# A change to a kernel

A Trainium2 kernel in raw Bass for eight cores. Each change is traced through the code before it is run; then its result is given, and at the end why.

## The inputs

From the reference program:

~~~python
D_MODEL = 2048
BATCH = 8
SEQ = 2048
DEPTH = 1
HEAD_DIM = 128
N_Q_HEADS = 8
N_KV_HEADS = 2
Q_GROUP = N_Q_HEADS // N_KV_HEADS
ATTN_WIDTH = N_Q_HEADS * HEAD_DIM
KV_WIDTH = N_KV_HEADS * HEAD_DIM
WINDOW = 128
BLOCK = 128
ROPE_THETA = 10000.0
CONV_WIDTH = D_MODEL // 2
CONV_K = 3
N_BRANCH = 2
N_MEM = 256
MEM_HEADS = 4
MEM_HEAD_DIM = 128
MEM_WIDTH = MEM_HEADS * MEM_HEAD_DIM
D_FF = -(-8 * D_MODEL // (3 * 256)) * 256
RMS_EPS = 1e-6
NEG_INF = -1e30
IN_SIZES = (ATTN_WIDTH, KV_WIDTH, KV_WIDTH, CONV_WIDTH, CONV_WIDTH, CONV_WIDTH, N_BRANCH * D_MODEL)
IN_WIDTH = sum(IN_SIZES)
IN_SPLITS = tuple(int(i) for i in np.cumsum(IN_SIZES)[:-1])
kernel_name = "hybrid_gated_swa_shortconv_encoder"
def setup_inputs(seed: int = 0) -> dict:
    key = jax.random.key(seed)
    ks = jax.random.split(key, 24)
    f32 = jnp.float32
    def w(k, shape, fan_in):
        return jax.random.normal(k, shape, f32) * (fan_in ** -0.5)
    def gain(k, shape):
        return 1.0 + 0.02 * jax.random.normal(k, shape, f32)
    L = DEPTH
    return {
        "x": jax.random.normal(ks[0], (BATCH, SEQ, D_MODEL), f32),
        "mem": jax.random.normal(ks[1], (BATCH, N_MEM, D_MODEL), f32),
        "g_mix": gain(ks[2], (L, D_MODEL)),
        "w_in": w(ks[3], (L, D_MODEL, IN_WIDTH), D_MODEL),
        "sink": 0.5 * jax.random.normal(ks[4], (L, N_Q_HEADS), f32),
        "conv_w": w(ks[5], (L, CONV_K, CONV_WIDTH), CONV_K),
        "b_gate": 0.1 * jax.random.normal(ks[6], (L, N_BRANCH * D_MODEL), f32),
        "w_attn_out": w(ks[7], (L, ATTN_WIDTH, D_MODEL), ATTN_WIDTH),
        "w_conv_out": w(ks[8], (L, CONV_WIDTH, D_MODEL), CONV_WIDTH),
        "w_o": w(ks[9], (L, D_MODEL, D_MODEL), D_MODEL),
        "g_cross": gain(ks[10], (L, D_MODEL)),
        "g_mem": gain(ks[11], (L, D_MODEL)),
        "w_cq": w(ks[12], (L, D_MODEL, MEM_WIDTH), D_MODEL),
        "w_ckv": w(ks[13], (L, D_MODEL, 2 * MEM_WIDTH), D_MODEL),
        "w_co": w(ks[14], (L, MEM_WIDTH, D_MODEL), MEM_WIDTH),
        "g_ffn": gain(ks[15], (L, D_MODEL)),
        "w_gate": w(ks[16], (L, D_MODEL, D_FF), D_MODEL),
        "w_up": w(ks[17], (L, D_MODEL, D_FF), D_MODEL),
        "w_down": w(ks[18], (L, D_FF, D_MODEL), D_FF),
        "g_final": gain(ks[19], (D_MODEL,)),
    }
~~~

## The kernel

This version passes the check below. Parts that the changes do not touch are left out, as marked.

~~~python
import numpy as np
from contextlib import ExitStack
import concourse.bass as bass
import concourse.mybir as mybir
from concourse.bass_utils import run_bass_kernel_spmd
F32 = mybir.dt.float32
BF16 = mybir.dt.bfloat16
ALU = mybir.AluOpType
AF = mybir.ActivationFunctionType
AX = mybir.AxisListType
P = 128
D = 2048
S = 2048
T = 1024
NT = S // T
HW = 512
# ... lines 17 to 19 left out
FGROUPS = (6, 6, 8, 8, 8, 8)
HALF_MAX = max(FGROUPS) // 2
LASTG = len(FGROUPS) - 1
# ... lines 23 to 60 left out
        self.nc, self.es, self.known = nc, es, known
        self.sems, self.count, self.at = {}, {}, {}
        self.bank, self.emptied, self.before = {}, {}, {}
# ... lines 64 to 68 left out
    def tick(self, name, key, by):
        self.count[name] = self.count.get(name, 0) + by
        assert key not in self.at, key
        self.at[key] = (name, self.count[name])
        return self.sem(name), by
# ... lines 74 to 78 left out
    def wait_ge(self, *key):
        found = self.board.event(key)
        if found is None:
            return
        name, value = found
        if self.met.get(name, 0) < value:
            self.met[name] = value
            self.e.wait_ge(self.board.sem(name), value)
    def tick(self, *key, empties=None):
        if empties is not None:
            self.board.emptied.setdefault(empties, []).append(key)
        return self.board.tick(self.name + " " + key[0], key, 1)
# ... lines 91 to 98 left out
        self.owners, self.slot, self.before, self.after, self.prev = owners, [], [], [], []
# ... lines 100 to 119 left out
        self.tail, self.final = queue, begun
# ... lines 121 to 134 left out
PAIR = [(c, hf) for c in range(16) for hf in range(2)]
OUT = [(c, hf) for i in range(8) for c, hf in ((2 * i, 0), (2 * i + 1, 1), (2 * i, 1), (2 * i + 1, 0))]
# ... lines 137 to 144 stand in the diff
FINAL_RING = SquareRing([(hf, "dve") for c, hf in PAIR], 2)
def ffn_units():
    lst = []
    for fg, nb in enumerate(FGROUPS):
# ... lines 149 to 160 left out
def blocks_of(unit):
    kind, fg, i = unit
    if kind == "o":
        return 2 * i, 2 * i + 1
    if kind in ("ga", "gc", "ac"):
        return i, i + 8
    return FSTART[fg] + i, FSTART[fg] + i + FGROUPS[fg] // 2
# ... lines 168 to 176 left out
    it, kind, fg, i, q = quad
# ... lines 178 to 183 left out
    it, kind, fg, i, q = quad
    if kind in ("gate", "ga", "gc"):
# ... lines 186 to 196 left out
class Memory:
    def __init__(self, arena, ps, size):
# ... lines 199 to 222 left out
        kv = self.alloc(16384)
# ... lines 224 to 229 left out
        self.hT = self.buf(BF16, (2, 16, HW))
# ... lines 231 to 237 left out
        self.xring = [self.view(x + 8192 + 2048 * i, F32, (HW,)) for i in range(6)]
        self.rstdM = self.view(x + 16384, F32, (NMEM,))
        self.rstd = self.view(x + 20480, F32, (2, HW))
# ... lines 241 to 243 left out
        self.sg = self.view(c_lo, F32, (4, HW))
# ... lines 245 to 247 left out
        self.xT = self.view(r, F32, (2, 16, HW))
# ... lines 249 to 252 left out
        self.ycT = self.view(r + 32768, BF16, (8, T))
# ... lines 254 to 257 left out
        self.branch = [self.view(r + 49152, F32, (4, HW)), self.view(r + 57344, F32, (4, HW))]
        self.attnX = [self.view(r + 16384 + 4096 * x, BF16, (4, 4, 128)) for x in range(3)]
        self.convX = [self.view(r + 28672, BF16, (4, HW))] + [self.view(c_lo + 4096 * x, BF16, (4, HW)) for x in range(2)]
# ... lines 261 to 263 left out
        self.mT = self.view(q, BF16, (2, 16, HW))
# ... lines 265 to 273 left out
        self.Ec = self.view(q + 8192, F32, (2, 4, NMEM))
        self.Pc = self.view(q + 16384, BF16, (2, 4, NMEM))
# ... lines 276 to 283 stand in the diff
        mT, ycT, yX = self.mT, self.ycT, self.convX
        att = self.qT
        h_ops = {"M1": hT[:, 0, 0:8, :], "M2": hT[:, 0, 8:16, :], "M3": hT[:, 1, 8:16, :], "M5": hT[:, 1, 0:8, :],
                 "M7": hX[:, 0, :, :], "M6": hX[:, 1, :, :], "M4": hX[:, 2, :, :]}
# ... lines 288 to 297 left out
    def alloc(self, nbytes):
        lo = self.top
# ... lines 300 to 302 left out
    def view(self, lo, dt, shape):
        n = int(np.prod(shape))
        a = self.arena[:, lo // 2: lo // 2 + n * DT_SIZE[dt] // 2]
        if dt != BF16:
            a = a.bitcast(dt)
        if len(shape) == 2:
            a = a.rearrange("p (a b) -> p a b", b=shape[1])
        elif len(shape) == 3:
            a = a.rearrange("p (a b c) -> p a b c", b=shape[1], c=shape[2])
        return a
    def buf(self, dt, shape):
        return self.view(self.alloc(int(np.prod(shape)) * DT_SIZE[dt]), dt, shape)
    def bank(self, i):
        return self.ps[:, i * 512:(i + 1) * 512]
    def gain(self, gi, c):
        return self.small[:, 64 + 16 * gi + c:65 + 16 * gi + c]
    def acc_of(self, owner, name):
        hf, eng = owner
# ... lines 321 to 324 left out
        it, kind, fg, i, q = quad
        op = self.ops["ac%d" % q if kind == "ac" else kind][name]
        return op[:, :, k, :] if kind == "ac" and q == 0 else op[:, k, :]
    def quad_weights(self, b, quad):
        it, kind, fg, i, q = quad
        unit = (kind, fg, i)
        ws = self.wsum[:, unit_no(it, unit) % 2, :, :]
        if kind == "down":
            w = self.wb[:, b.piece_at[(it, "down", fg, 2 * i + q)] % NBUF, :]
            n = 64 * FGROUPS[fg]
            a11, a12, a21, a22 = [w[:, n * x:n * (x + 1)] for x in range(4)]
            s1, s2, s4 = [ws[:, x, 512 * q:512 * q + n] for x in range(3)]
        else:
            p1, p2 = [self.wb[:, b.piece_at[(it, kind, j)] % NBUF, :] for j in blocks_of(unit)]
            n = 512 if kind == "ac" else 1024
            lo = 1024 * q
            a11, a12, a21, a22 = p1[:, lo:lo + n], p1[:, lo + n:lo + 2 * n], p2[:, lo:lo + n], p2[:, lo + n:lo + 2 * n]
            s1, s2, s4 = [ws[:, x, 512 * q:512 * q + n] for x in range(3)]
        return {"M1": a11, "M2": a12, "M3": s4, "M4": a22, "M5": s1, "M6": s2, "M7": a21}
    def branch_weights(self, b, it, unit):
        ws = self.wsum[:, unit_no(it, unit) % 2, :, :]
# ... lines 346 to 348 left out
def tensor_program(b, m, pe):
# ... lines 350 to 361 left out
        b.bank[key] = i
# ... lines 363 to 366 left out
    def weights(*key):
        n = len(b.pieces)
        b.pieces.append(key)
        pe.wait_ge("w", n)
        return m.wb[:, n % NBUF, :]
# ... lines 372 to 374 left out
    def reserve(*key):
        i = n_taken[0] % 8
        n_taken[0] += 1
        b.before[key] = holder[i]
        holder[i] = key
        b.bank[key] = i
# ... lines 381 to 386 left out
    def project(keys, w, rhs, ready, KC=16, k0=0, N=HW):
# ... lines 388 to 405 left out
    def token_sums(key, parts, n=HW):
        out = take(*key)
        for i, (a, ready) in enumerate(parts):
            pe.wait_ge(*ready)
            mm = e.matmul(out[:, 0:n], m.onesF, a, start=i == 0, stop=i == len(parts) - 1)
        mm.then_inc(*made(*key))
# ... lines 412 to 418 left out
    def ring_parts(name, it, ring, hf):
        return [(m.acc_of(o, name), ("sum", name, it, ring.final[o])) for o in sorted(ring.final) if o[0] == hf]
# ... lines 421 to 501 left out
    def qkv_next():
        for g in range(2):
            w = columns_of("in", 8 + g)
            for hf in range(2):
                lo = 128 if hf == 0 else 0
# ... lines 507 to 512 left out
        for hf in range(2):
# ... lines 514 to 566 left out
    def gate_pairs(it, stage, pairs, ready, together, between):
        groups = []
# ... lines 569 to 581 stand in the diff
                pe.wait_ge(ready, it, hf, k)
                mm = e.matmul(bank, w[:, k, :], m.hT[:, hf, k, :], start=k == 0, stop=k == 15)
                if k == 7 and tell and j == ws[-1][1]:
# ... lines 585 to 590 stand in the diff
            for q in quads_of(unit):
                piece(it, "down", fg, 2 * i + q)
        else:
            for j in blocks_of(unit):
                piece(it, kind, j)
                b.pieces[-1] = {"ga": ("in", 36 + j), "gc": ("in", 52 + j)}.get(kind, (kind, j))
        for name in STEPS:
# ... lines 598 to 603 stand in the diff
            project(both("ya", it, c), w, lambda i, k: m.qT[k // 4][:, 4 * i:4 * i + 4, k % 4, :], lambda i, k: ("attn", it, 15), KC=8)
        for c, w in zip((c1, c2), ws):
            project(both("yc", it, c), w, lambda i, k: m.ycT[:, k, i * HW:(i + 1) * HW], lambda i, k: ("ycT", it, k, i), KC=8, k0=8)
            spent()
        gate_pairs(it, "mix", [[("ga", c, ("in", 36 + c)) for c in (c1, c2)], [("gc", c, ("in", 52 + c)) for c in (c1, c2)]], "hn", False, None)
        for unit in MIX_UNITS:
            run(it, unit)
    def out_proj(it):
        c1, c2 = blocks_of(("o", 0, 0))
        ws = [columns_of("o", c) for c in (c1, c2)]
# ... lines 614 to 627 left out
    def cross(it):
# ... lines 629 to 653 left out
        def value(u):
# ... lines 655 to 659 left out
                mm = e.matmul(out, m.Vm[:, j, h * 128:(h + 1) * 128], m.PTc[:, u % 2, j, :], start=j == 0, stop=j == 1)
            mm.then_inc(*made("cv", it, u))
        def outputs(hf, q):
            for c in range(4 * q, 4 * q + 4):
                out = take("co", it, hf, c)
                for k in range(4):
                    pe.wait_ge("oc", it, 4 * hf + k)
                    mm = e.matmul(out, wc[q][:, c % 4, k * 128:(k + 1) * 128], m.qcT[:, k, hf, :], start=k == 0, stop=k == 3)
                mm.then_inc(*made("co", it, hf, c))
            if hf == 1:
                spent()
        for t in range(12):
# ... lines 672 to 684 left out
            if t >= 8:
                outputs(0, t - 8)
        for q in range(4):
            outputs(1, q)
            if q == 1:
                token_sums(("RX", it, 0), ring_parts("co", it, CO_RING, 0))
    def step(quad, name):
        it, kind, fg, i, q = quad
        w = m.quad_weights(b, quad)[name].rearrange("p (k c) -> p k c", c=128)
        n = {"down": FGROUPS[fg] // 2, "ac": 4}.get(kind, 8)
        p1, p2 = [b.piece_at[(it, kind, fg, 2 * i + q) if kind == "down" else (it, kind, j)] for j in blocks_of((kind, fg, i))]
# ... lines 696 to 698 left out
        elif name == "M5":
            pe.wait_ge("ws", *quad, 1)
# ... lines 701 to 728 left out
        half = 1 if name in ("M3", "M5") else 0
# ... lines 730 to 758 left out
    def ffn(it):
# ... lines 760 to 763 left out
        half = FGROUPS[LASTG] // 2
# ... lines 765 to 786 left out
    for it in range(NT):
# ... lines 788 to 796 left out
def vector_program(b, m, dve):
    e = dve.e
    ropes = [0]
    def product(*key, bank=None):
        dve.wait_ge("mm", *key)
        return m.bank(b.bank[(bank,) + key[1:] if bank else key])
# ... lines 803 to 812 left out
            e.tensor_tensor(a, a, slots[ring.slot[i]], ALU.add).then_inc(*dve.tick("sum", name, it, i))
# ... lines 814 to 859 left out
        e.scalar_tensor_tensor(o, o, m.gain(3, c), r, ALU.mult, ALU.mult).then_inc(*dve.tick("final", it, hf, c))
    def q_ropes(it, h):
        for hf in range(2):
# ... lines 863 to 906 left out
    def qkv_next():
# ... lines 908 to 914 left out
        for hf in range(2):
            dve.wait_ge("rstd", 1, "mix", hf)
            scale_tables(1, hf, hf * HW, HW, m.rstd[:, hf, :])
        for g in range(2):
            for hf in range(2):
                lo = 128 if hf == 0 else 0
# ... lines 921 to 929 left out
    def conv(it):
# ... lines 931 to 937 left out
        for hf in range(2):
# ... lines 939 to 943 left out
        for j in range(8):
# ... lines 945 to 962 left out
                e.tensor_copy(m.usave[:, j:j + 1], u[:, T:T + 1]).then_inc(*dve.tick("border", it, j))
# ... lines 964 to 966 left out
                e.tensor_copy(u[:, 0:1], m.usave[:, j:j + 1]).then_inc(*dve.tick("border", it, j))
# ... lines 968 to 972 left out
            for hf in range(2):
                t = slice(hf * HW, (hf + 1) * HW)
                dve.wait_ge("conv", it, j, hf)
                e.tensor_tensor(m.ycT[:, j, t], product("b", it, j, hf), ca[:, t], ALU.mult).then_inc(*dve.tick("ycT", it, j, hf, empties=("b", it, j, hf)))
            if it == 0 and j < 4:
                dve.wait_ge("rstd", 0, "mem")
                e.tensor_tensor(m.KmT[:, j, :], product("m", j)[:, 0:NMEM], m.rstdM, ALU.mult).then_inc(*dve.tick("Km", j, empties=("m", j)))
            attend(it, s0 + 3 * j + 2)
    def residual(name, it, key, hf, c):
# ... lines 982 to 992 stand in the diff
            if u == 0:
                dve.wait_ge("mm", "M4", *quad_keys(it, OUT_UNITS[-1])[0])
            e.tensor_copy(m.qcT[:, h, hf, :], product("cq", it, u)).then_inc(*dve.tick("qc", it, u, empties=("cq", it, u)))
        def value(u):
            e.tensor_copy(m.qcT[:, u % 4, u // 4, :], product("cv", it, u)).then_inc(*dve.tick("oc", it, u, empties=("cv", it, u)))
# ... lines 998 to 1006 left out
        def scores(u):
# ... lines 1008 to 1012 left out
            e.tensor_tensor(m.st_ng[:, s4, :], m.st_mx[:, s4, :], m.rq[:, 1, 4 * hf:4 * hf + 4], ALU.mult).then_inc(*dve.tick("cneg", it, u))
        def outputs(hf, q):
            for c in range(4 * q, 4 * q + 4):
# ... lines 1016 to 1024 stand in the diff
            if t == 1:
# ... lines 1026 to 1028 left out
                e.tensor_scalar(m.rq[:, 1, :], m.rq[:, 0, :], -1.0, None, ALU.mult).then_inc(*dve.tick("rqneg", it))
# ... lines 1030 to 1040 left out
    def weight_sums(it, unit, x):
        kind, fg, i = unit
        for quad in quad_keys(it, unit)[0:1] if kind == "ac" else quad_keys(it, unit):
            w = m.branch_weights(b, it, unit) if kind == "ac" else m.quad_weights(b, quad)
            p1, p2 = [b.piece_at[(it, kind, fg, 2 * i + quad[4]) if kind == "down" else (it, kind, j)] for j in blocks_of(unit)]
            a11, a12, a21, a22, s1, s2, s4 = [w[name] for name in ("M1", "M2", "M7", "M4", "M5", "M6", "M3")]
# ... lines 1047 to 1055 left out
                e.tensor_tensor(s1, a21, a22, ALU.add).then_inc(*dve.tick("ws", *quad, 1))
# ... lines 1057 to 1059 left out
                e.tensor_tensor(s2, s1, a11, ALU.subtract).then_inc(*dve.tick("ws", *quad, 2))
            elif x == 3:
                dve.wait_ge("ws", *quad, 1)
                e.tensor_tensor(a21, a11, a21, ALU.subtract).then_inc(*dve.tick("ws", *quad, 3))
            else:
                dve.wait_ge("ws", *quad, 2)
                e.tensor_tensor(s4, a12, s2, ALU.subtract).then_inc(*dve.tick("ws", *quad, 4))
            if kind == "ac":
                b.at[("ws",) + quad[0:4] + (1, x)] = b.at[("ws",) + quad + (x,)]
    def token_block_sums(stage, it, x, blocks, b11_b21, b12_b22, ready):
        for k2 in blocks:
            k = slice(2 * k2, 2 * k2 + 2)
            k_hi = slice(8 + 2 * k2, 10 + 2 * k2)
            lo, hi, X = b11_b21, b12_b22, m.hX
# ... lines 1074 to 1099 left out
    def attention_sums(it):
        g0, g1 = m.qTf[:, 0, :, :], m.qTf[:, 1, :, :]
        t1, t2 = slice(0, 4), slice(4, 8)
# ... lines 1103 to 1105 left out
        e.tensor_tensor(t3, g1[:, t2, :], g0[:, t2, :], ALU.subtract).then_inc(*dve.tick("yS", it, 0, 3))
        dve.wait_ge("yS", it, 0, 3)
        e.tensor_tensor(g0[:, t2, :], g0[:, t2, :], g0[:, t1, :], ALU.subtract).then_inc(*dve.tick("yS", it, 0, 1))
        dve.wait_ge("yS", it, 0, 1)
        e.tensor_tensor(s2, g1[:, t2, :], g0[:, t2, :], ALU.subtract).then_inc(*dve.tick("yS", it, 0, 2))
        dve.wait_ge("yS", it, 0, 2)
        e.tensor_tensor(s4, g1[:, t1, :], s2, ALU.subtract).then_inc(*dve.tick("yS", it, 0, 4))
    def a_sums(it, fg, k, x):
# ... lines 1114 to 1122 left out
        elif x == 2:
            dve.wait_ge("aS", it, fg, 1, k)
            e.tensor_tensor(a[:, 4, k, :], a[:, 3, k, :], a[:, 1, k, :], ALU.subtract).then_inc(*dve.tick("aS", it, fg, 2, k))
        else:
            dve.wait_ge("a21", it, fg, k)
            dve.wait_ge("aS", it, fg, 2, k)
            e.tensor_tensor(a[:, 5, k, :], a[:, 2, k, :], a[:, 4, k, :], ALU.subtract).then_inc(*dve.tick("aS", it, fg, 4, k))
    def seed2(quad):
        for emptied in b.known.emptied[b.known.before[("C",) + quad]] if b.known else ():
            dve.wait_ge(*emptied)
# ... lines 1133 to 1138 stand in the diff
        dst = v5
        bank = product("M7", *quad, bank="B")
        if kind == "gate":
            dst = m.sg[:, 3, :]
            pfg, pi = (fg, i - 1) if i else (fg - 1, FGROUPS[fg - 1] // 2 - 1)
            dve.wait_ge("a22", it, pfg, pi)
        elif kind in ("ga", "gc"):
            dst = m.branch[kind == "gc"][:, 3, :]
            dve.wait_ge("mT", it, 1, blocks_of(("ac", 0, i - 1))[1])
# ... lines 1148 to 1153 left out
        it, kind, fg, i, q = quad
# ... lines 1155 to 1159 left out
        it, kind, fg, i, q = quad
# ... lines 1161 to 1176 left out
    def seven_products(it, unit, after):
        kind, fg, i = unit
# ... lines 1179 to 1184 left out
        if kind in ("gate", "ga", "gc"):
            seed2(quad)
            if kind == "gate" and (fg, i) == (0, 1):
                first_ups(it, 1)
# ... lines 1189 to 1194 stand in the diff
                for x in (3, 1, 2, 4):
                    a_sums(it, 0, 0, x)
# ... lines 1197 to 1202 stand in the diff
            c22(quad)
            weights_of_next(1, 2)
            gate_times_up(it, fg, i, 1, "a12", product("M3", *quad, bank="C"), ("C",) + quad)
            if fg != LASTG:
# ... lines 1207 to 1212 left out
        elif kind == "ac":
            for quad in keys:
                seed2(quad)
            for quad in keys:
                gated_branch(quad, "M2", "A", 0)
# ... lines 1218 to 1228 stand in the diff
                add_to_x(quad, "M2", "A", 0, 0)
            for quad in keys:
# ... lines 1231 to 1241 left out
    def first_branches(it, hf, q):
        for x, c in enumerate(blocks_of(("ac", 0, 0))):
            kind = ("ga", "gc")[q]
            place = 2 * x + hf
            y = m.branch[q][:, place, :]
            key = ("plain", it, kind, c, hf)
            dve.wait_ge("y out", it, q, place)
            dve.wait_ge("sig", it, q, 0, place)
# ... lines 1250 to 1261 stand in the diff
        first = MIX_UNITS[0]
        weight_sums(it, first, 1)
# ... lines 1264 to 1274 left out
        for n, (c, hf) in enumerate([(c, hf) for c in blocks_of(("o", 0, 0)) for hf in range(2)]):
# ... lines 1276 to 1286 left out
    def first_ups(it, hf):
        for x, j in enumerate(blocks_of(("up", 0, 0))):
            place = 2 * x + hf
# ... lines 1290 to 1294 left out
    def last_add(it, hf, c):
        key = ("last", it, c, hf)
        x = m.xT[:, hf, c, :]
        bank = product(*key)
        dve.wait_ge(*added_before(it, LASTG, hf, c))
# ... lines 1300 to 1307 stand in the diff
        first = FFN_UNITS[0]
        weight_sums(it, first, 1)
        h_sums("ffn", it, 2)
# ... lines 1311 to 1314 left out
        if it + 1 < NT:
            for c in range(16):
                for hf in range(2):
                    last_add(it, hf, c)
# ... lines 1319 to 1324 stand in the diff
            add_squares("final", it, FINAL_RING, FINAL_RING.tail, m.sqf)
        else:
            for hf in range(2):
                for c in range(16):
# ... lines 1329 to 1331 left out
                    if hf == 1 and c >= 1:
                        dve.wait_ge("rstd", it, "fin", 0)
# ... lines 1334 to 1339 left out
    for it in range(NT):
# ... lines 1341 to 1349 left out
def scalar_program(b, m, act):
    e = act.e
    def product(*key, bank=None):
        act.wait_ge("mm", *key)
        return m.bank(b.bank[(bank,) + key[1:] if bank else key])
# ... lines 1355 to 1362 left out
    def rsqrt(key, dst, src, bias, *event):
        act.wait_ge("eps")
        e.activation(dst, src, AF.Ln, bias=m.epsb, scale=1.0 / D).then_inc(*act.tick("ln", *event, empties=key))
        act.wait_ge("ln", *event)
        if bias is None:
            e.activation(dst, dst, AF.Exp, scale=-0.5).then_inc(*act.tick(*event))
        else:
            e.activation(dst, dst, AF.Exp, bias=bias, scale=-0.5).then_inc(*act.tick(*event))
# ... lines 1371 to 1448 left out
    def qkv_next():
        done = [0]
        def finals(n):
            for i in range(done[0], done[0] + n):
                if i % 2:
                    hf, c = i // 16, i % 16
                    o = m.xT[:, hf, c, :]
                    act.wait_ge("x3", 0, LASTG, hf, c)
                    e.activation(o, o, AF.Copy, scale=m.gain(3, c)).then_inc(*act.tick("fin gain", 0, hf, c))
            done[0] += n
        for hf in range(2):
            rsqrt(("R", 1, hf), m.rstd[:, hf, :], product("R", 1, hf), None, "rstd", 1, "mix", hf)
# ... lines 1461 to 1466 stand in the diff
            e.activation(m.kT[:, g, 896:1152], m.kKeep[:, g, :], AF.Copy).then_inc(*act.tick("k back", g))
# ... lines 1468 to 1497 left out
    def mix(it):
        if it == 0:
            for i in range(2):
# ... lines 1501 to 1503 left out
                e.activation(m.vKeep[i], m.Vt[:, 7 + i, :], AF.Copy).then_inc(*act.tick("V kept", i))
            for part in (1, 2):
# ... lines 1506 to 1511 stand in the diff
                    place = 2 * x + hf
                    bank = product(kind, it, c, hf)
                    act.wait_ge("cu", it, 7, 1)
                    e.activation(m.branch[q][:, place, :], bank, AF.Copy).then_inc(*act.tick("y out", it, q, place, empties=(kind, it, c, hf)))
        for hf in range(2):
# ... lines 1517 to 1526 left out
        it, kind, fg, i, _ = quad
        hf, c = place % 2, blocks_of(("ac", 0, i - 1))[place // 2]
# ... lines 1529 to 1531 left out
    def out_proj(it):
        def item(n):
# ... lines 1534 to 1536 left out
            if n == 0:
                for quad in quad_keys(it, MIX_UNITS[-2]):
                    act.wait_ge("mm", "M4", *quad)
            e.activation(m.hT[:, hf, c, :], x, AF.Copy, scale=m.gain(1, c)).then_inc(*act.tick("h2", it, hf, c))
# ... lines 1541 to 1544 left out
            seven_products(it, unit)
# ... lines 1546 to 1552 stand in the diff
                act.wait_ge("mm", "cv", it, u - 2)
            e.activation(m.PTc[:, u % 2, :, :].rearrange("p a b -> p (a b)"), product("ct", it, u).bitcast(BF16), AF.Copy).then_inc(
                *act.tick("ptc", it, u, empties=("ct", it, u)))
        def scores(u):
            hf, s4 = u // 4, u % 4
            act.wait_ge("cneg", it, u)
            for n in range(4):
# ... lines 1560 to 1562 left out
                e.activation(m.Ec[:, u % 2, n, :], product("cs", it, u, n // 2)[:, o:o + NMEM], AF.Exp, bias=m.st_ng[:, s4, n:n + 1],
                             scale=m.rq[:, 0, 4 * hf + n:4 * hf + n + 1], accum_out=m.st_l[:, s4, n:n + 1]).then_inc(
                    *act.tick("ec", it, u, n, empties=("cs", it, u, n // 2) if n % 2 else None))
        def outputs(hf, q):
            if hf == 1 and q == 2:
                scale_of_h3(it, 0)
            for c in range(4 * q, 4 * q + 4):
# ... lines 1570 to 1578 stand in the diff
                    rsqrt(("xr", it, hf), m.rq[:, 0, 4 * hf:4 * hf + 4], product("xr", it, hf)[:, 0:4], m.lnS, "rq", it, hf)
# ... lines 1580 to 1588 left out
        for emptied in b.known.emptied[b.known.before[("B",) + quad]] if b.known else ():
            act.wait_ge(*emptied)
        bank = product("M1", *quad, bank="A")
        e.activation(m.bank(b.bank[("B",) + quad]), bank, AF.Copy).then_inc(*act.tick("seed1", *quad))
    def v5(quad):
        place, prev = v5_place(quad)
        bank = product("M5", *quad, bank="E")
# ... lines 1596 to 1599 left out
        for emptied in b.known.emptied[b.known.before[("C",) + quad]] if b.known else ():
            act.wait_ge(*emptied)
        bank = product("M6", *quad, bank="B")
# ... lines 1603 to 1610 left out
        kind, fg, i = unit
# ... lines 1612 to 1623 left out
        elif kind in ("ga", "gc"):
# ... lines 1625 to 1629 left out
        elif kind in ("down", "o"):
# ... lines 1631 to 1636 left out
    def ffn(it):
# ... lines 1638 to 1642 left out
        half = FGROUPS[LASTG] // 2
        if it + 1 < NT:
            for c in range(16):
# ... lines 1646 to 1659 stand in the diff
                for c in range(16):
                    act.wait_ge("x3", it, LASTG, hf, c)
                    square("last", it, LAST_RING, 16 * hf + c, m.xT[:, hf, c, :], m.sq4)
# ... lines 1663 to 1665 left out
            for c in range(1, 16, 2):
                o = m.xT[:, 1, c, :]
                e.activation(o, o, AF.Copy, scale=m.gain(3, c)).then_inc(*act.tick("fin gain", it, 1, c))
    for it in range(NT):
# ... lines 1670 to 1678 left out
def gpsimd_program(b, m, d, pool):
# ... lines 1680 to 1682 left out
    def weights(n=1):
        for _ in range(n):
            i = issued[0]
            pieces = b.known.pieces if b.known else b.pieces
            if i >= len(pieces):
                return
            issued[0] += 1
            ne = piece_elems(pieces[i])
            if i >= NBUF and b.known:
                for done in b.known.piece_done[i - NBUF]:
                    pool.wait_ge(*done)
            event = pool.landed("w", i % NBUF, "w", i)
            e.dma_start(out=m.wb[:, i % NBUF, 0:ne], in_=d.wp[PIDX[pieces[i]], :, 0:ne]).then_inc(*event)
# ... lines 1696 to 1705 left out
            e.tensor_tensor(a, a, slots[ring.slot[i]], ALU.add).then_inc(*pool.tick("sum", name, it, i))
# ... lines 1707 to 1737 left out
    def qkv_first():
# ... lines 1739 to 1752 left out
        for i in range(4):
# ... lines 1754 to 1762 stand in the diff
        q_rope(0, 0, 1)
        for h in range(1, 8):
            weights()
# ... lines 1766 to 1772 left out
    def qkv_next():
# ... lines 1774 to 1780 left out
                    e.tensor_tensor(o, o, m.nacc[:, hf, :], ALU.mult).then_inc(*pool.tick("final", 0, hf, c))
            done[0] += n
        weights(2)
        for g in range(2):
            for hf in range(2):
                lo = 128 if hf == 0 else 0
# ... lines 1787 to 1800 left out
    def conv(it):
        s0 = EARLY[it]
        for j in range(8):
# ... lines 1804 to 1808 left out
            for hf in range(2):
                t = slice(hf * HW, (hf + 1) * HW)
                e.tensor_tensor(ca[:, t], ca[:, t], m.rstd[:, hf, :], ALU.mult).then_inc(*pool.tick("conv", it, j, hf))
# ... lines 1812 to 1856 stand in the diff
                for quad in quad_keys(it, unit):
                    _, _, _, _, q = quad
                    g = m.branch[q][:, 3, :]
# ... lines 1860 to 1866 stand in the diff
        for n in range(4):
            add_squares("out", it, OUT_RING, OUT_RING.after[n], m.sq2)
        for unit in OUT_UNITS:
            quad = quad_keys(it, unit)[0]
            for which, c in enumerate(out_blocks(quad)):
# ... lines 1872 to 1877 left out
                e.tensor_tensor(x, x, m.v5[:, v5_place(quad)[0], :], ALU.add).then_inc(*pool.tick("x1" if which else "x1p", it, 1, c))
# ... lines 1879 to 1888 stand in the diff
            for n in (1, 3):
                if u >= 2:
                    pool.wait_ge("mm", "ct", it, u - 2)
                e.tensor_scalar(m.Pc[:, u % 2, n, :], m.Ec[:, u % 2, n, :], m.st_r[:, u % 4, n:n + 1], None, ALU.mult).then_inc(*pool.tick("pc", it, u, n))
# ... lines 1893 to 1900 stand in the diff
            if 4 <= t < 8:
                weights()
# ... lines 1903 to 1908 left out
        for q in range(4):
# ... lines 1910 to 1917 stand in the diff
            keys = quad_keys(it, unit)
            if kind == "gate":
                weights(2)
            elif kind == "up":
# ... lines 1922 to 1925 left out
                e.tensor_tensor(m.aT[:, 3, i, :], m.v5[:, v5_place(quad)[0], :], m.sg[:, 3, :], ALU.mult).then_inc(*pool.tick("a22", it, fg, i))
# ... lines 1927 to 1957 left out
                e.tensor_tensor(o, o, m.rstd[:, 1, :], ALU.mult).then_inc(*pool.tick("final", it, 1, c))
    for it in range(NT):
# ... lines 1960 to 1969 left out
def sync_program(b, m, d, sp):
# ... lines 1971 to 1973 left out
    def x_in(dst, c, t0, n, *event):
        place = n_x[0] % 16
# ... lines 1976 to 1982 left out
    def out(it, hf, c):
        sp.wait_ge("final", it, hf, c)
        place = n_out[0] % 8
# ... lines 1986 to 2005 left out
    def out_proj(it):
        for quad in quad_keys(it, MIX_UNITS[-1]):
            sp.wait_ge("mm", "M4", *quad)
        for c, hf in PAIR:
            if hf == 1 and c == 8:
                for place in range(4):
                    sp.wait_ge("mT", it, place % 2, blocks_of(("ac", 0, 7))[place // 2])
            x_in(m.xT[:, hf, c, :], c, T * it + hf * HW, HW, "xr", it, hf, c)
    def next_x(i):
        c, hf = PAIR[i]
        if i >= 6:
            cp, hp = PAIR[i - 6]
            sp.wait_ge("h", 1, hp, cp)
            sp.wait_ge("sq", "next", 1, i - 6)
        x_in(m.xring[i % 6], c, T + hf * HW, HW, "xn", 0, i)
# ... lines 2021 to 2032 stand in the diff
                    out(it, hf, c)
# ... lines 2034 to 2036 left out
    for it in range(NT):
# ... lines 2038 to 2043 left out
    for it in range(NT):
        for hf in range(2):
# ... lines 2046 to 2049 left out
        self.x = nc.dram_tensor("xT", [D, S], F32, kind="ExternalInput").ap()
# ... lines 2051 to 2084 left out
        kind = key[0]
        if kind in Ws:
# ... lines 2087 to 2138 left out
~~~

## The check

Each version is built for the chip and then run in the instruction-level simulator with its race detector on. The run must end, and the outputs must be finite and agree with the reference within bounds. A version can fail by a data race, a semaphore race, a deadlock, NaN or inf, wrong values, a read of memory that it has not written, or a refusal by the build. The simulator fills memory that was never written with NaN and refuses most reads of bytes that still belong to an earlier tile. The race detector takes semaphore waits and drains, with what follows from them, as order. Queue order serves between TensorE's matmuls and transposes, except in the row-tile case below; on another engine it does not order a compute instruction's write after an earlier compute instruction's read, whatever the distance. It also counts as data races, when nothing orders them, two engines on one PSUM bank and 32-partition quadrant, reads included; two matmuls from different row tiles of one tiling mode into one bank and quadrant; and two Pool instructions in which different Q7 cores both read or both write the same 16 partitions, the cores being counted from each operand's start partition. A wait on an engine's compute instruction covers its earlier compute instructions. Most reads of SBUF or PSUM bytes last written under another tensor's name are refused, padding included.

## Change 1, to the kernel above

~~~diff
--- before.py
+++ after.py
@@ -137,8 +137,6 @@
 OUT_RING = SquareRing([(hf, "pool" if hf else "dve") for c, hf in OUT], 2)
 CO = [(hf, c) for hf in range(2) for c in range(16)]
 CO_RING = SquareRing([(hf, "dve" if c % 3 == 1 else "pool") for hf, c in CO], 8, closed=(15,))
-POOL_NORM = (2, 5, 8, 11, 14)
-DVE_NORM = [c for c in range(16) if c not in POOL_NORM]
 LAST_RING = SquareRing([(hf, "dve" if c % 2 else "pool") for hf, c in CO], 4, closed=(15,))
 STEPS = ("M1", "M5", "M6", "M2", "M7", "M3", "M4")
 NEXT_RING = SquareRing([(hf, "pool") for c, hf in PAIR], 2)
@@ -276,8 +274,9 @@
         self.PTc = self.view(q + 20480, BF16, (2, 2, HW))
         sqS = self.view(q + 24640, F32, (4, HW))
         self.sq4 = [sqx[:, i, :] for i in range(4)]
-        self.sqf = [self.sg[:, i, :] for i in range(2)]
-        self.sqn = [self.sg[:, i, :] for i in range(2, 4)]
+        border = self.view(kv + 8192, F32, (4, HW))
+        self.sqf = [border[:, i, :] for i in range(2)]
+        self.sqn = [border[:, i, :] for i in range(2, 4)]
         self.sq6 = self.sq4[0:2] + [sqS[:, i, :] for i in range(4)]
         self.sq8 = self.sq4 + [sqS[:, i, :] for i in range(4)]
         hT, hX, aT = self.hT, self.hX, self.aT
@@ -569,13 +568,11 @@
         for pair in [pairs[0] + pairs[1]] if together else pairs:
             ws = [(kind, j, columns_of(*key)) for kind, j, key in pair]
             groups += [ws[0:2], ws[2:4]] if together else [ws]
-            half_of_pair(it, stage, ws, ready, 0, False)
-        if between:
-            token_sums(*between)
+            half_of_pair(it, stage, ws, ready, 0, False, between)
         for ws in groups:
             half_of_pair(it, stage, ws, ready, 1, ws is groups[-1])
             spent(2)
-    def half_of_pair(it, stage, ws, ready, hf, tell):
+    def half_of_pair(it, stage, ws, ready, hf, tell, between=None):
         out = [take("plain", it, kind, j, hf) for kind, j, _ in ws]
         for k in range(16):
             for (kind, j, w), bank in zip(ws, out):
@@ -585,6 +582,8 @@
                     mm.then_inc(*made("first half", stage, it))
                 if k == 15:
                     mm.then_inc(*made("plain", it, kind, j, hf))
+            if k == 8 and between:
+                token_sums(*between)
     def run(it, unit):
         kind, fg, i = unit
         if kind == "down":
@@ -598,6 +597,8 @@
             for quad in quad_keys(it, unit):
                 step(quad, name)
     def mix(it):
+        for hf in range(2):
+            reserve("rstd", it, hf)
         c1, c2 = blocks_of(("ac", 0, 0))
         ws = [columns_of("ac", c) for c in (c1, c2)]
         for c, w in zip((c1, c2), ws):
@@ -982,11 +983,11 @@
         x = m.xT[:, hf, c, :]
         e.tensor_tensor(x, product(*key), x, ALU.add).then_inc(*dve.tick(name, it, hf, c, empties=key))
     def normalise(it, hf, c):
-        if hf == 1 and c == 0 or hf == 0 and c == 0:
-            dve.wait_ge("rstd", it, "ffn", hf)
+        dve.wait_ge("rstd", it, "ffn", hf)
         dve.wait_ge("x2", it, hf, c)
         dve.wait_ge("mm", "cq", it, 4 * hf + 3)
-        e.scalar_tensor_tensor(m.hT[:, hf, c, :], m.xT[:, hf, c, :], m.gain(2, c), m.rstd[:, hf, :], ALU.mult, ALU.mult).then_inc(*dve.tick("h3", it, hf, c))
+        e.scalar_tensor_tensor(m.hT[:, hf, c, :], m.xT[:, hf, c, :], m.gain(2, c), m.bank(b.bank[("RX", it, hf)]), ALU.mult, ALU.mult).then_inc(
+            *dve.tick("h3", it, hf, c, empties=("RX", it, hf) if c == 15 else None))
     def cross(it):
         def queries(u):
             hf, h = u // 4, u % 4
@@ -1016,9 +1017,6 @@
                 i = 16 * hf + c
                 residual("x2", it, ("co", it, hf, c), hf, c)
                 add_squares("co", it, CO_RING, CO_RING.after[i], m.sq8)
-                if hf == 1 and q >= 2:
-                    for k in DVE_NORM[(11 * (c - 8)) // 8:(11 * (c - 7)) // 8]:
-                        normalise(it, 0, k)
         for t in range(12):
             if t < 8:
                 queries(t)
@@ -1133,6 +1131,24 @@
         bank = product("M6", *quad, bank="B")
         dve.wait_ge("v5", *quad)
         e.tensor_tensor(m.bank(b.bank[("C",) + quad]), bank, m.v5[:, v5_place(quad)[0], :], ALU.add).then_inc(*dve.tick("seed2", *quad))
+    def conv_sums(it):
+        y = m.ycT
+        lo, hi, t1, t2 = slice(0, 4), slice(4, 8), slice(0, HW), slice(HW, T)
+        for c in blocks_of(("ac", 0, 0)):
+            dve.wait_ge("mm", "yc", it, c, 1)
+        e.tensor_tensor(m.convX[0], y[:, hi, t2], y[:, lo, t2], ALU.subtract).then_inc(*dve.tick("yS", it, 1, 3))
+        dve.wait_ge("yS", it, 1, 3)
+        e.tensor_tensor(y[:, lo, t2], y[:, lo, t2], y[:, lo, t1], ALU.subtract).then_inc(*dve.tick("yS", it, 1, 1))
+        dve.wait_ge("yS", it, 1, 1)
+        e.tensor_tensor(m.convX[1], y[:, hi, t2], y[:, lo, t2], ALU.subtract).then_inc(*dve.tick("yS", it, 1, 2))
+        dve.wait_ge("yS", it, 1, 2)
+        e.tensor_tensor(m.convX[2], y[:, hi, t1], m.convX[1], ALU.subtract).then_inc(*dve.tick("yS", it, 1, 4))
+    def branches(it, i, places):
+        for place in places:
+            hf, c = place % 2, blocks_of(("ac", 0, i))[place // 2]
+            for q in range(2):
+                dve.wait_ge("y", it, q, i, place)
+            e.tensor_tensor(m.mT[:, hf, c, :], m.branch[0][:, place, :], m.branch[1][:, place, :], ALU.add).then_inc(*dve.tick("mT", it, hf, c))
     def c22(quad):
         it, kind, fg, i, _ = quad
         v5 = m.v5[:, v5_place(quad)[0], :]
@@ -1189,6 +1205,7 @@
                 h_sums("ffn", it, 4)
             elif (kind, i) == ("ga", 1):
                 first_branches(it, 1, 1)
+                branches(it, 0, (1, 3))
                 h_sums("mix", it, 4)
             c22(quad)
             if kind == "gate" and (fg, i) == (0, 1):
@@ -1197,6 +1214,8 @@
             weights_of_next(1, 2, 3, 4)
             if (kind, i) == ("ga", 1):
                 attention_sums(it)
+            elif (kind, i) == ("gc", 1):
+                conv_sums(it)
         elif kind == "up":
             seed2(quad)
             gate_times_up(it, fg, i, 0, "a11", product("M2", *quad, bank="A"), ("A",) + quad)
@@ -1218,11 +1237,14 @@
             for quad in keys:
                 c22(quad)
             weights_of_next(1, 2)
+            branches(it, i, [0])
             for quad in keys:
                 gated_branch(quad, "M3", "C", 1)
             weights_of_next(3)
+            branches(it, i, [1])
             for quad in keys:
                 gated_branch(quad, "M4", "B", 2)
+            branches(it, i, [2, 3])
             weights_of_next(4)
         else:
             for quad in keys:
@@ -1250,12 +1272,15 @@
             e.tensor_tensor(y, m.bank(b.bank[key]), y, ALU.mult).then_inc(*dve.tick("y", it, q, 0, place, empties=key))
     def mix(it):
         for hf in range(2):
-            for c in DVE_NORM:
+            for c in range(16):
                 dve.wait_ge("mm", "b", it, 7, 1)
+                dve.wait_ge("rstd in bank", it, hf)
                 h = m.hT[:, hf, c, :]
-                e.tensor_tensor(h, h, m.rstd[:, hf, :], ALU.mult).then_inc(*dve.tick("hn", it, hf, c))
+                e.tensor_tensor(h, h, m.bank(b.bank[("rstd", it, hf)]), ALU.mult).then_inc(
+                    *dve.tick("hn", it, hf, c, empties=("rstd", it, hf) if c == 15 else None))
         for q in range(2):
             first_branches(it, 0, q)
+        branches(it, 0, (0, 2))
         h_sums("mix", it, 3)
         first_branches(it, 1, 0)
         h_sums("mix", it, 1)
@@ -1300,8 +1325,9 @@
         e.tensor_tensor(x, bank, x, ALU.add).then_inc(*dve.tick("x3", it, LASTG, hf, c, empties=key))
     def ffn(it):
         add_squares("co", it, CO_RING, CO_RING.tail, m.sq8)
-        for c in DVE_NORM:
-            normalise(it, 1, c)
+        for hf in range(2):
+            for c in range(16):
+                normalise(it, hf, c)
         first_ups(it, 0)
         h_sums("ffn", it, 3)
         h_sums("ffn", it, 1)
@@ -1319,6 +1345,8 @@
                     add_squares("final", it, FINAL_RING, FINAL_RING.after[2 * c + hf], m.sqf)
                 for i in range(3 * c, min(32, 3 * c + 3)):
                     cn, hn = PAIR[i]
+                    if i % 3 == 2:
+                        continue
                     dve.wait_ge("xn", it, i)
                     dve.wait_ge("mm", "M4", it, "up", LASTG, FGROUPS[LASTG] // 2 - 1, 0)
                     e.tensor_scalar(m.hT[:, hn, cn, :], m.xring[i % 6], m.gain(0, cn), None, ALU.mult).then_inc(*dve.tick("h", it + 1, hn, cn))
@@ -1461,6 +1489,9 @@
             rsqrt(("C", 1, hf), m.rcol[:, 4 * hf:4 * hf + 4], product("C", 1, hf)[:, 0:4], None, "rcol", 1, hf)
         for hf in range(2):
             rsqrt(("RF", 0, hf), m.nacc[:, hf, :], product("RF", 0, hf), None, "rstd", 0, "fin", hf)
+        act.wait_ge("sum", "next", 1, NEXT_RING.final[(1, "pool")])
+        for hf in range(2):
+            act.wait_ge("sum", "final", 0, FINAL_RING.final[(hf, "dve")])
         for i in range(2):
             e.activation(m.Vt[:, 7 + i, :], m.vKeep[i], AF.Copy).then_inc(*act.tick("V back", 7 + i))
         for g in range(2):
@@ -1506,6 +1537,10 @@
                 for g in range(2):
                     act.wait_ge("k", 0, g, part)
             e.activation(m.kKeep, m.kT[:, :, 896:1152], AF.Copy).then_inc(*act.tick("kept"))
+        for hf in range(2):
+            for emptied in b.known.emptied[b.known.before[("rstd", it, hf)]] if b.known else ():
+                act.wait_ge(*emptied)
+            e.activation(m.bank(b.bank[("rstd", it, hf)]), m.rstd[:, hf, :], AF.Copy).then_inc(*act.tick("rstd in bank", it, hf))
         for q, kind in enumerate(("ya", "yc")):
             for x, c in enumerate(blocks_of(("ac", 0, 0))):
                 for hf in range(2):
@@ -1546,7 +1581,8 @@
         for n in range(28, 32):
             item(n)
     def scale_of_h3(it, hf):
-        rsqrt(("RX", it, hf), m.rstd[:, hf, :], product("RX", it, hf), None, "rstd", it, "ffn", hf)
+        bank = product("RX", it, hf)
+        rsqrt(None, bank, bank, None, "rstd", it, "ffn", hf)
     def cross(it):
         def turn(u):
             if u >= 2:
@@ -1570,9 +1606,6 @@
                 x = m.xT[:, hf, c, :]
                 act.wait_ge("x2", it, hf, c)
                 square("co", it, CO_RING, 16 * hf + c, x, m.sq8)
-                if c in POOL_NORM:
-                    act.wait_ge("mm", "cq", it, 4 * hf + 3)
-                    e.activation(m.hT[:, hf, c, :], x, AF.Copy, scale=m.gain(2, c)).then_inc(*act.tick("h3r", it, hf, c))
         for t in range(12):
             if t == 1:
                 for hf in range(2):
@@ -1646,14 +1679,14 @@
                 for hf in range(2):
                     act.wait_ge("x3", it, LASTG, hf, c)
                     if c == 0:
-                        for name in ("a11", "a12"):
-                            act.wait_ge(name, it, LASTG, half - 1)
+                        act.wait_ge("mm", "M4", it, "up", LASTG, half - 1, 0)
+                        act.wait_ge("a22", it, LASTG, half - 1)
                     square("final", it, FINAL_RING, 2 * c + hf, m.xT[:, hf, c, :], m.sqf)
                 for i in range(3 * c, min(32, 3 * c + 3)):
                     act.wait_ge("xn", it, i)
-                    if i == 0:
-                        for name in ("a21", "a22"):
-                            act.wait_ge(name, it, LASTG, half - 1)
+                    cn, hn = PAIR[i]
+                    if i % 3 == 2:
+                        e.activation(m.hT[:, hn, cn, :], m.xring[i % 6], AF.Copy, scale=m.gain(0, cn)).then_inc(*act.tick("h", it + 1, hn, cn))
                     square("next", it + 1, NEXT_RING, i, m.xring[i % 6], m.sqn)
         else:
             for hf in range(2):
@@ -1754,9 +1787,9 @@
             pool.wait_ge("halo sq", i)
         halving("halo sum", m.xf, (1024, 512, 256, 128), m.accH)
         add_squares("first", 0, FIRST_RING, FIRST_RING.tail, m.sq6)
+        weights(4)
         for g in range(2):
             rope(HW, m.kT[:, g, HW:T], "k", 0, g, 1)
-        weights(4)
         for g in range(2):
             rope(128, m.kT[:, g, T:T + 128], "k", 0, g, 2)
         weights()
@@ -1812,45 +1845,8 @@
             attend(it, s0 + 3 * j + 1)
             weights(2 if it == 0 else 1)
             attend(it, s0 + 3 * j + 2)
-    def scale_h(it, hf):
-        for c in POOL_NORM:
-            pool.wait_ge("mm", "b", it, 7, 1)
-            h = m.hT[:, hf, c, :]
-            e.tensor_tensor(h, h, m.rstd[:, hf, :], ALU.mult).then_inc(*pool.tick("hn", it, hf, c))
-    def branches(it, i, places):
-        for place in places:
-            hf, c = place % 2, blocks_of(("ac", 0, i))[place // 2]
-            for q in range(2):
-                pool.wait_ge("y", it, q, i, place)
-            e.tensor_tensor(m.mT[:, hf, c, :], m.branch[0][:, place, :], m.branch[1][:, place, :], ALU.add).then_inc(*pool.tick("mT", it, hf, c))
-    def conv_sums(it, x):
-        y = m.ycT
-        lo, hi, t1, t2 = slice(0, 4), slice(4, 8), slice(0, HW), slice(HW, T)
-        if x == 3:
-            for c in blocks_of(("ac", 0, 0)):
-                pool.wait_ge("mm", "yc", it, c, 1)
-            e.tensor_tensor(m.convX[0], y[:, hi, t2], y[:, lo, t2], ALU.subtract).then_inc(*pool.tick("yS", it, 1, 3))
-        elif x == 1:
-            pool.wait_ge("yS", it, 1, 3)
-            e.tensor_tensor(y[:, lo, t2], y[:, lo, t2], y[:, lo, t1], ALU.subtract).then_inc(*pool.tick("yS", it, 1, 1))
-        elif x == 2:
-            pool.wait_ge("yS", it, 1, 1)
-            e.tensor_tensor(m.convX[1], y[:, hi, t2], y[:, lo, t2], ALU.subtract).then_inc(*pool.tick("yS", it, 1, 2))
-        else:
-            pool.wait_ge("yS", it, 1, 2)
-            e.tensor_tensor(m.convX[2], y[:, hi, t1], m.convX[1], ALU.subtract).then_inc(*pool.tick("yS", it, 1, 4))
     def mix(it):
-        scale_h(it, 0)
-        weights(2)
-        scale_h(it, 1)
-        conv_sums(it, 3)
-        conv_sums(it, 1)
-        branches(it, 0, (0, 2))
-        conv_sums(it, 2)
-        weights(2)
-        conv_sums(it, 4)
-        weights(2)
-        branches(it, 0, (1, 3))
+        weights(6)
         for unit in MIX_UNITS:
             kind, fg, i = unit
             if kind == "ac":
@@ -1860,7 +1856,6 @@
                     pool.wait_ge("c22", *quad)
                     pool.wait_ge("sig", it, q, i, 3)
                     e.tensor_tensor(g, m.v5[:, v5_place(quad)[0], :], g, ALU.mult).then_inc(*pool.tick("y", it, q, i, 3))
-                branches(it, i, (0, 3, 1, 2))
             weights(2)
     def out_proj(it):
         weights(2)
@@ -1879,10 +1874,6 @@
                 weights()
             for n in range(4 * unit[2], 4 * unit[2] + 4):
                 add_squares("out", it, OUT_RING, OUT_RING.after[n], m.sq2)
-    def normalise(it, hf, c):
-        pool.wait_ge("rstd", it, "ffn", hf)
-        pool.wait_ge("h3r", it, hf, c)
-        e.tensor_tensor(m.hT[:, hf, c, :], m.hT[:, hf, c, :], m.rstd[:, hf, :], ALU.mult).then_inc(*pool.tick("h3", it, hf, c))
     def cross(it):
         def weigh(u):
             pool.wait_ge("cinv", it, u)
@@ -1893,8 +1884,6 @@
         def outputs(hf, q):
             for c in range(4 * q, 4 * q + 4):
                 add_squares("co", it, CO_RING, CO_RING.after[16 * hf + c], m.sq8)
-                if hf == 1 and c >= 11:
-                    normalise(it, 0, POOL_NORM[c - 11])
             if hf == 1:
                 weights()
         for t in range(12):
@@ -1910,8 +1899,6 @@
             outputs(1, q)
     def ffn(it):
         add_squares("co", it, CO_RING, CO_RING.tail, m.sq8)
-        for c in POOL_NORM:
-            normalise(it, 1, c)
         weights(4)
         for unit in FFN_UNITS:
             kind, fg, i = unit
@@ -2021,12 +2008,13 @@
     def ffn(it):
         if it + 1 < NT:
             sp.wait_ge("mm", "M4", it, "up", LASTG, FGROUPS[LASTG] // 2 - 1, 0)
-            for i in range(32):
+            for i in range(6):
                 next_x(i)
-            sp.wait_ge("sum", "next", 1, NEXT_RING.final[(1, "pool")])
-            for hf in range(2):
-                sp.wait_ge("sum", "final", 0, FINAL_RING.final[(hf, "dve")])
+            for name in ("a11", "a12", "a21", "a22"):
+                sp.wait_ge(name, it, LASTG, FGROUPS[LASTG] // 2 - 1)
             tables(it + 1)
+            for i in range(6, 32):
+                next_x(i)
         else:
             for hf in range(2):
                 for c in range(16):
~~~

### Trace

1. Hunks in order:
   - The POOL_NORM and DVE_NORM lists go.
   - sqf and sqn move from sg to `kv + 8192`.
   - gate_pairs passes `between` into half_of_pair, which issues token_sums at k == 8.
   - PE mix reserves two banks, ("rstd", it, 0) and ("rstd", it, 1).
   - DVE normalise reads bank ("RX", it, hf) as its fourth operand and empties it at c == 15.
   - DVE cross loses normalise(it, 0, k).
   - DVE gains conv_sums and branches, and their calls.
   - DVE mix scales all 16 chunks from the rstd bank. DVE ffn normalises both halves.
   - At the iteration boundary DVE skips i % 3 == 2 and ACT does those h writes.
   - ACT qkv_next gains three waits before V back.
   - ACT mix copies rstd into the reserved banks. scale_of_h3 works in place in the RX bank with key None.
   - ACT loses h3r.
   - Pool loses scale_h, branches, conv_sums and normalise. Its weights calls move.
   - SP reorders next_x and tables.

2. Is `m.bank(...)` legal as an operand of the DVE norm? In `e.scalar_tensor_tensor(m.hT[:, hf, c, :], m.xT[:, hf, c, :], m.gain(2, c), m.bank(...), ...)` the tensor inputs are xT in SBUF and one PSUM bank, and the gain is a pointer scalar. The Trainium skill's PSUM page allows VectorE at most one tensor input from PSUM, so this holds. The mix form, h times bank, also has a single PSUM input. The ACT Ln and Exp on a bank read and write fp32 there, which the same page allows for a 4-byte dtype.

3. Is the in-place rsqrt ordered? Ln ticks "ln", `act.wait_ge("ln", *event)` follows, then Exp ticks ("rstd", it, "ffn", hf). DVE now runs `dve.wait_ge("rstd", it, "ffn", hf)` for every c, so its bank reads come after Exp. That pair closes. The first argument is None, however, so `empties=key` becomes `empties=None`: the Ln no longer counts as emptying ("RX", it, hf). The only emptier left is `empties=("RX", it, hf) if c == 15`, the h3 tick of chunk 15.

4. The mix banks. Two reserves come first, then project takes ya for c1 (2), ya for c2 (2), yc for c1 (2) and yc for c2 (2). With the rotation `i = n_taken[0] % 8`, from slot 0: rstd takes 0 and 1, ya takes 2 to 5, yc c1 takes 6 and 7, and yc c2 takes 0 and 1 again. So yc c2 needs ("hn", it, 0, 15) and ("hn", it, 1, 15). Is there a cycle? DVE issues all 32 hn at the head of its mix. They wait for "b" products, already finished, and for "rstd in bank". ACT issues that copy ahead of its "y out" loop. None of these needs yc c2, so the rotation moves on.

5. The rstd copy on ACT reads m.rstd, which the ACT rsqrt wrote. At it 0 the printed `act.wait_ge("k", 0, g, part)` precedes it, and further waits come from the previous holders of the banks, whose names are left out. Nothing printed shows a missing order.

6. The RX banks in cross. PE runs:
   `for q in range(4): outputs(1, q)` and `if q == 1: token_sums(("RX", it, 0), ...)`.
   Each outputs(1, q) does `take("co", it, hf, c)` for 4 chunks, and token_sums does one `take`. Number RX 0's take n. Then c = 8, 9, 10, 11 are n+1 to n+4 (q = 2) and c = 12, 13, 14, 15 are n+5 to n+8 (q = 3). Chunk 15 gets (n + 8) % 8, the bank of RX 0. No other take stands between, since spent() belongs to weight pieces.

7. The body of take is left out apart from `b.bank[key] = i`. The printed reserve uses the shared counter `n_taken[0] % 8`, `holder[i]` and `b.before`, so take is read as the same rotation. Consumers that write a reserved bank wait for `b.known.emptied[b.known.before[...]]`. A take needs the same wait, as a matmul may not overwrite a bank whose old holder is still to be read.

8. Who empties RX 0 before chunk 15's matmul? Before the change it was ACT's Ln in `scale_of_h3(it, 0)`, issued at hf == 1, q == 2, ahead of the squares of c = 8. That needed only RX 0 itself, so PE could go on. Now it is DVE's h3 of (hf 0, c 15).

9. Where does DVE issue that? The cross call `normalise(it, 0, k)` was removed from outputs. The only calls left are in ffn: `for hf in range(2): for c in range(16): normalise(it, hf, c)`, after `add_squares("co", it, CO_RING, CO_RING.tail, m.sq8)`. DVE's cross comes earlier and ends with outputs(1, 3), whose last trip runs `residual("x2", it, ("co", it, 1, 15), 1, 15)`. That starts with product(*key): `dve.wait_ge("mm", "co", it, 1, 15)`.

10. Follow it with it = 0. PE at take ("co", 0, 1, 15) waits for ("h3", 0, 0, 15). DVE stands at `dve.wait_ge("mm", "co", 0, 1, 15)` in outputs(1, 3), and h3 (0, 0, 15) lies later in its stream. DVE waits on PE and PE waits on DVE. Could the wait be covered already? h3 ticks only in normalise, so its semaphore cannot reach that value by another path. ACT cannot help: `act.wait_ge("x2", it, hf, c)` for (1, 15) also follows the DVE residual.

11. Might the wait be absent because the list is empty? The board is built with a known earlier pass, and `tick` appends the h3 key under ("RX", 0, 0) in emptied. So the second pass finds one entry. Were take to omit the wait, the matmul of chunk 15 would overwrite the bank DVE still has to read. The shared convention points to the wait.

12. RX 1 in the ffn: the first half of the plain products takes 4 banks, token_sums a fifth at k == 8, and the second halves four more. The last of these lands on the first plain bank, a gate product's, which ACT's silu empties, and DVE's hf 1 norms need only RX 1. No cycle there.

13. The remaining places. conv_sums on DVE waits for each previous "yS" step and for both yc products; attention_sums has the same shape. branches waits for both "y" events per place, and places (0, 2), (1, 3) for i = 0 follow their first_branches. The sqf and sqn move to kv is guarded by ACT's waits before V back and by M4 and a22 at c == 0; the kv layout is left out. SP's tables waits on a11 to a22. None of this is reached before step 10's point in iteration 0.

14. Weighing: the cycle of steps 6 to 10 needs no particular timing, since it follows from the bank rotation and DVE's program order. It is met in the first iteration's cross stage. The only soft spot is the unseen body of take. The forecast is that PE and DVE wait for each other for ever.

Verdict before the run: it deadlocks (chance of passing: 7 in 100).

### Result

The version deadlocked.

~~~text
DeadlockException: Deadlock detected!
simulate(): machine quiescent with 5 timeline(s) still parked — deadlock:
  Core 0: DVE waits for PE, PE waits for DVE.
  Core 0: DVE is stuck at I-21205 (EventSemaphore, just before kernel.py:984): pe_mm (Sem103) is 557 and must be >= 558. PE I-5222 (Matmult, kernel.py:668) would add 1, but comes 4 instructions after I-5218, where PE is stuck; 1764 more instructions would add to it.
  Core 0: PE is stuck at I-5218 (EventSemaphore, just before kernel.py:668): dve_h3 (Sem154) is 0 and must be >= 16. DVE I-21215 (TensorScalarPtr, kernel.py:989) would add 1, but comes 10 instructions after I-21205, where DVE is stuck; 63 more instructions would add to it.
  Core 0: ACT is stuck at I-27996 (EventSemaphore, just before kernel.py:1390): dve_x2 (Sem153) is 31 and must be >= 32. DVE I-21206 (TensorTensor, kernel.py:984) would add 1, but comes 1 instruction after I-21205, where DVE is stuck; 32 more instructions would add to it.
  Core 0: PL is stuck at I-31597 (EventSemaphore, just before kernel.py:1728): pe_mm (Sem103) is 557 and must be >= 558. PE I-5222 (Matmult, kernel.py:668) would add 1, but comes 4 instructions after I-5218, where PE is stuck; 1764 more instructions would add to it.
  Core 0: SP is stuck at I-34048 (EventSemaphore, just before kernel.py:1965): pe_mm (Sem103) is 557 and must be >= 1142. PE I-5222 (Matmult, kernel.py:668) would add 1, but comes 4 instructions after I-5218, where PE is stuck; 1764 more instructions would add to it.
~~~

## Trying a fix

Steps 6 to 10 found it. PE, stuck at I-5218, needs dve_h3 16, which is ("h3", 0, 0, 15); DVE, stuck at I-21205, needs pe_mm 558 for chunk 15. RX 0 must be taken after the last co bank; ACT's read of it moves later too.

~~~diff
--- before.py
+++ after.py
@@ -688,5 +688,5 @@
         for q in range(4):
             outputs(1, q)
-            if q == 1:
+            if q == 3:
                 token_sums(("RX", it, 0), ring_parts("co", it, CO_RING, 0))
     def step(quad, name):
@@ -1601,5 +1601,5 @@
                     *act.tick("ec", it, u, n, empties=("cs", it, u, n // 2) if n % 2 else None))
         def outputs(hf, q):
-            if hf == 1 and q == 2:
+            if hf == 1 and q == 3:
                 scale_of_h3(it, 0)
             for c in range(4 * q, 4 * q + 4):
~~~

No co take then follows RX 0, whose slot was chunk 8's and is emptied by its x2. The first plain halves take four slots, RX 1 the fifth; RX 0's slot returns in the second halves, after DVE can issue every h3 of half 0. ACT now waits before chunk 12's square, which likely holds up no needed x2. The main risk is a fault at the iteration boundary, in the moved kv squares or the reordered tables, which the deadlock hid. Chance of passing: 66 in 100.

The patched version passed the check.

The run confirms that the patch cures the cycle; the kernel was not run on a chip. "RX 0 must be taken after the last co bank" is too strong: by the rotation, a take before chunk 9 already keeps chunk 15 off RX 0's slot. With the later place ACT's scale also waits for the last co products, which the cure does not need. The two moved lines were not tested apart. The forecast's takes in `ffn` rest on left-out lines.

## Why change 1 failed

The rotation `i = n_taken[0] % 8` gives each new holder the bank held eight takes earlier, and the new holder waits for whatever empties the old one. The emptying must not stand behind a wait for that new holder. Before the change ACT's Ln emptied RX 0 in `cross`, ahead of the square of chunk 8. The change left the emptying to DVE's h3 of chunk 15 in `ffn`, behind DVE's wait for co chunk 15, the new holder. The rule is the code's rotation and emptying waits. A chip would hang too: the Trainium skill's hang page names unsatisfiable semaphore waits as a cause.

The trace in hindsight. Steps 6 to 10 decided it, and the message bears them out.

The last sentence of step 13 is false where it covers `conv_sums` and `branches`: their calls run in `mix`, which comes before `cross`, so iteration 0 had already reached them. The forecast did not turn on it.

Steps 7 and 11 took the left-out body of `take` to wait for the emptying, as the printed writers of reserved banks do; PE's wait on dve_h3 confirms it. Step 12 rested on the left-out PE `ffn` for the grouped call. Steps 5 and 13 leaned on left-out holders and layout. In the failing run neither PE nor DVE reached `ffn` or the second iteration; the patched version ran through both and passed.

To carry over. When a change moves the last read of a rotating PSUM bank, count the takes until that bank comes round and check that the reader's new place does not stand behind a wait for the product that takes the bank again, or for anything that can only follow that product.
